# A change to a kernel

A Trainium2 kernel in Tile. Each change is traced through the code before it is run; then its result is given, and at the end why.

## The inputs

From the reference program:

~~~python
D_MODEL = 1024
BATCH = 1
SEQ = 1024
DEPTH = 1
DEC_BATCH = 8
DEC_SEQ = 1
PAST_LEN = 4096
PAGE_SIZE = 128
D_MIX = D_MODEL
W_A = D_MIX // 2
W_B = D_MIX - W_A
DH_A = 64
E_A = 2 * DH_A
H_A = W_A // E_A
G_B = 4
C_B = W_B // G_B
CHUNK = 128
H_M = 4
DH_M = D_MODEL // H_M
N_MEM = 256
D_FF = ((8 * D_MODEL // 3 + 127) // 128) * 128
NB = 32
MAX_DIST = 128
BLOCK_Q = 128
MIX_IN = 3 * W_A + 2 * W_B
LN_EPS = 1e-5
NEG_INF = -1e30
ALPHA = (2 * DEPTH) ** 0.25
BETA = (8 * DEPTH) ** -0.25
kernel_name = 'hymba_diffattn_sgu_macaron_deepnorm_step'
~~~

The reference program's inputs, by name, type and shape:

~~~text
x_prompt: float32 [1, 1024, 1024]
x_sample: float32 [8, 1, 1024]
mem_prompt: float32 [1, 256, 1024]
cache_k: float32 [1, 320, 128, 4, 128]
cache_v: float32 [1, 320, 128, 4, 128]
cache_mem_k: float32 [1, 8, 256, 4, 256]
cache_mem_v: float32 [1, 8, 256, 4, 256]
page_table: int32 [8, 32]
rel_bias: float32 [32, 4]
ln_g: float32 [1, 4, 1024]
ln_b: float32 [1, 4, 1024]
ffn1_w_in: float32 [1, 1024, 5632]
ffn1_w_out: float32 [1, 2816, 1024]
w_mix_in: float32 [1, 1024, 2560]
w_mix_out: float32 [1, 1024, 1024]
lambda_q1: float32 [1, 64]
lambda_k1: float32 [1, 64]
lambda_q2: float32 [1, 64]
lambda_k2: float32 [1, 64]
subln_g: float32 [1, 128]
sgu_ln_g: float32 [1, 512]
sgu_ln_b: float32 [1, 512]
sgu_w: float32 [1, 4, 128, 128]
sgu_b: float32 [1, 4, 128]
xq_w: float32 [1, 1024, 1024]
xkv_w: float32 [1, 1024, 2048]
xo_w: float32 [1, 1024, 1024]
ffn2_w_in: float32 [1, 1024, 5632]
ffn2_w_out: float32 [1, 2816, 1024]
~~~

## The kernel

This version passes the check below. Parts that the changes do not touch are left out, as marked.

~~~python
import math
from contextlib import ExitStack
import concourse.bass as bass
import concourse.tile as tile
from concourse import mybir
from concourse.masks import make_identity
F32 = mybir.dt.float32
F32R = mybir.dt.float32r
I32 = mybir.dt.int32
AF = mybir.ActivationFunctionType
ALU = mybir.AluOpType
AX = mybir.AxisListType
P = 128
D = 1024
KT = 8
SEQ = 1024
# ... lines 17 to 22 stand in the diff
AHEAD = 2
FREE = object()
ALPHA = 2.0 ** 0.25
EPS = 1e-5
NEG = -1e30
class Trunk:
# ... lines 29 to 33 left out
        self.dec, self.dstage, self.credit, self.anchor, self.pe_last = None, 0, 0.0, None, None
        self.rate = [2.6, 1.0, 0.0, 0.0]
        self.cst = self.pool("cst", 1)
        self.wp = self.pool("wp", 1)
        self.slots()
        self.dram = self.pool("scr", 1, space=bass.MemoryType.DRAM)
# ... lines 40 to 42 left out
    def pool(self, name, bufs, ctx=None, **kw):
        return (ctx or self.ctx).enter_context(self.tc.tile_pool(name=name, bufs=bufs, **kw))
    def mm_bank(self, name="mm"):
        return self.psA.tile([P, 512], F32, tag="mm", name=name)
    def dx_bank(self, name="dx"):
        return self.psB.tile([P, 512], F32, tag="dx", name=name)
    def dec_bank(self):
        return self.psD.tile([P, 512], F32, tag="dec", name="dec")
    def split(self, hi, lo, src):
        self.nc.scalar.copy(hi, src)
        self.nc.vector.tensor_tensor(lo, src, hi.bitcast(F32), op=ALU.subtract)
    def spawn(self, gen):
        self.bg.append(gen)
        return gen
    def chain(self, prev, gen):
        def run():
            while prev in self.bg and prev not in self.free:
                yield
            for x in gen:
                if x is FREE:
                    self.free.append(me)
                yield
        me = run()
        return self.spawn(me)
    def tick(self, n=1):
        for _ in range(n):
# ... lines 69 to 77 left out
        for _ in range(n):
# ... lines 79 to 92 left out
    def drain(self, *gens):
        for g in gens or list(self.bg):
            for _ in g:
                pass
            if g in self.bg:
                self.bg.remove(g)
    def unit(self, src, kt=KT):
        nc = self.nc
        raw = self.raw()
        pool, bufs = self.wpools[self.wnext % len(self.wpools)]
        self.wnext += 1
        wh = pool.tile([P, D], F32R, tag="wh", bufs=bufs, name="wh")
        wl = pool.tile([P, D], F32R, tag="wl", bufs=bufs, name="wl")
        dst = raw.rearrange("p (k c) -> p k c", k=kt) if kt > 1 else raw
# ... lines 107 to 109 left out
    def slots(self, extra=None, n=0):
        self.wpools = [(self.wp, NW)] * NW + [(extra, n)] * n
        self.wnext = 0
    def col_unit(self, w, c0):
        return self.unit(w[:, c0:c0 + P].rearrange("(k p) c -> p k c", p=P))
    def row_unit(self, w, r0):
        return self.unit(w[r0:r0 + P, :], kt=1)
    def proj(self, ps, w, xh, xl, first=0):
        mm = self.nc.tensor.matmul
        wh, wl = w
        for i in range(KT):
            k = (first + i) % KT
            ks = slice(k * P, (k + 1) * P)
            mm(ps, wh[:, ks], xh[:, k], start=(i == 0), stop=False)
            mm(ps, wh[:, ks], xl[:, k], start=False, stop=False)
            self.pe_last = mm(ps, wl[:, ks], xh[:, k], start=False, stop=(i == KT - 1))
            if i % 4 == 3:
                self.beat(12 * xh.shape[2])
    def constants(self):
        nc, cst = self.nc, self.cst
        self.ident = cst.tile([P, P], F32, name="ident")
# ... lines 131 to 137 left out
        self.gsub = cst.tile([P, 1], F32, name="gsub")
        self.neglam = cst.tile([P, 1], F32, name="neglam")
        self.lncol = cst.tile([P, 64], F32, name="lncol")
    def raw(self):
        return self.wp.tile([P, D], F32, tag="raw", bufs=2, name="raw")
# ... lines 143 to 145 left out
        rows = t[:64, :P]
        nc.sync.dma_start(rows[0:32], a["ln_g"].rearrange("o l (k p) -> (o l k) p", p=P))
        nc.sync.dma_start(rows[32:64], a["ln_b"].rearrange("o l (k p) -> (o l k) p", p=P))
        ps = self.dx_bank()
        nc.tensor.transpose(ps[:, :64], rows, self.ident[:64, :64])
        nc.sync.dma_start(self.gsub, a["subln_g"].rearrange("o p -> p o"))
        nc.vector.tensor_scalar(self.gsub, self.gsub, 0.8, None, op0=ALU.mult)
# ... lines 153 to 171 left out
        ps = self.dx_bank()
# ... lines 173 to 184 left out
    def rstd(self, out, var, eps, pool, scale=1.0):
        nc = self.nc
        n, w = out.shape
        ve = pool.tile([P, w], F32, tag="ve", bufs=2, name="ve")[:n]
        t = pool.tile([P, w], F32, tag="vt", bufs=2, name="vt")[:n]
        nc.vector.tensor_scalar(ve, var, scale, eps, op0=ALU.mult, op1=ALU.add)
        nc.vector.tensor_scalar(out.bitcast(I32), ve.bitcast(I32), -0.5, float(0x5F3759DF), op0=ALU.mult, op1=ALU.add)
        s = 1.0
        for _ in range(3):
            if w == 1:
                nc.vector.scalar_tensor_tensor(t, out, ve, out, op0=ALU.mult, op1=ALU.mult)
            else:
                nc.vector.tensor_tensor(t, out, out, op=ALU.mult)
                nc.vector.tensor_tensor(t, t, ve, op=ALU.mult)
            nc.vector.scalar_tensor_tensor(out, t, -3.0 * s * s, out, op0=ALU.add, op1=ALU.mult)
            s = -2.0 * s * s * s
        nc.vector.tensor_scalar(out, out, 1.0 / s, None, op0=ALU.mult)
    def layer_norm(self, y, l, eps, pool, hi, lo, post=None, nsub=2):
# ... lines 203 to 216 left out
        for s, t1 in zip(subs, t1s):
# ... lines 218 to 220 left out
            nc.vector.tensor_tensor(ys, ys, ps.unsqueeze(1).to_broadcast([P, KT, w]), op=ALU.subtract)
            t2 = pool.tile([P, 4, w], F32, tag="t2", bufs=1, name="t2")
            nc.scalar.activation(t1, ys[:, 0:4], AF.Square)
            nc.scalar.activation(t2, ys[:, 4:8], AF.Square)
            nc.vector.tensor_tensor(t1, t1, t2, op=ALU.add)
# ... lines 226 to 239 stand in the diff
        for i, t0 in enumerate(cols):
            u = 2 * P - t0 if i == 2 else 0
            nc.tensor.matmul(ps[:, t0 + u:t0 + P], self.ones, dg[:, i, u:], start=True, stop=True)
        rb = ps.unsqueeze(1).to_broadcast([P, 4, n])
        for k0 in (0, 4):
            ks = slice(k0, k0 + 4)
# ... lines 246 to 259 left out
        for step in range(2):
# ... lines 261 to 275 left out
        for cols, op in ((slice(l * KT, l * KT + KT), ALU.mult), (slice(32 + l * KT, 32 + l * KT + KT), ALU.add)):
# ... lines 277 to 288 left out
        mm = nc.tensor.matmul
# ... lines 290 to 294 left out
        xs = a["x_sample"].rearrange("i o c -> (i o) c")
# ... lines 296 to 299 left out
        ps = self.dec_bank()
# ... lines 301 to 304 left out
        w_in, w_out = a["ffn1_w_in"][0], a["ffn1_w_out"][0]
# ... lines 306 to 325 left out
        ps = self.dec_bank()
# ... lines 327 to 336 left out
        ps = self.dec_bank()
        for hh in range(2):
# ... lines 339 to 341 left out
        for hh in range(2):
# ... lines 343 to 347 left out
        R = dk.tile([P, 5, P], F32, name="R")
# ... lines 349 to 369 left out
        pt = dk.tile([P, ND], I32, name="pt")
        src = a["page_table"]
# ... lines 372 to 376 left out
        nc.vector.tensor_scalar(pt, pt, 6, None, op0=ALU.logical_shift_left)
# ... lines 378 to 415 left out
        ps = self.dec_bank()
# ... lines 417 to 422 left out
        ps = self.dec_bank()[:, :64]
# ... lines 424 to 430 left out
        ps = self.dec_bank()[:, :64]
        mm(ps, self.ones, m, start=True, stop=True)
# ... lines 433 to 451 left out
        st = dk.tile([ND, 6], F32, name="dst")
        mv = dk.tile([ND, 2], F32, name="dmv")
# ... lines 454 to 467 left out
        ps = self.dec_bank()
# ... lines 469 to 472 left out
    def dec_out(self, src, k0, pool):
        nc = self.nc
        oh = pool.tile([P, 4, ND], F32R, tag="doh", bufs=1, name="doh")
# ... lines 476 to 482 stand in the diff
        q = nc.gpsimd
        pages = a["cache_v"].rearrange("o g (a b) h e -> (o g a) (b h e)", b=2)
        vo = dv.tile([P, 512], F32, name="vo")
        for s in range(ND):
            if s % 4 == 0:
                ps = self.dec_bank()
            cs = slice((s % 4) * P, (s % 4 + 1) * P)
            vn = dv.tile([1, 512], F32, tag="vnew", bufs=1, name="vnew")
            q.dma_start(vn, self.rows[2, s:s + 1, :])
            for rr in range(16):
                st = self.dec_stage()
# ... lines 494 to 520 left out
        ps = self.dec_bank()
# ... lines 522 to 533 left out
    def ffn(self, w_in, w_out, XH, XL, A, sl, groups, gp, ready, after, order=CHUNKS, before=None, rows=None):
# ... lines 535 to 537 left out
        def hidden(wab, c, G, f):
            s = sl[c]
            n = s.stop - s.start
            pa = self.mm_bank()[:, :n]
            self.proj(pa, wab[0], XH[c][:, :, s], XL[c][:, :, s])
            pb = self.mm_bank()[:, :n]
            self.proj(pb, wab[1], XH[c][:, :, s], XL[c][:, :, s])
            g = gp.tile([P, CH], F32, tag="g", bufs=2, name="g")[:, :n]
            nc.scalar.activation(g, pa, AF.Silu)
            self.anchor = nc.vector.tensor_tensor(g, g, pb, op=ALU.mult)
            gh = gp.tile([P, CH], F32R, tag="gh", name="gh")[:, :n]
            gl = gp.tile([P, CH], F32R, tag="gl", name="gl")[:, :n]
            self.split(gh, gl, g)
            G[f, c] = (gh, gl)
            self.tick()
            self.tick()
# ... lines 554 to 576 left out
        for gi, gn in enumerate(groups):
            fs = list(range(f0, f0 + gn))
            f0 += gn
            G = {}
# ... lines 581 to 632 left out
    def bcast(self, dst, src):
        self.nc.sync.dma_start(dst, src.to_broadcast(list(dst.shape)))
# ... lines 635 to 646 left out
        ps = self.mm_bank()
# ... lines 648 to 654 left out
    def proj_group(self, units, XH, XL, sl, evac, ready=None, after=None, order=CHUNKS, first=0):
# ... lines 656 to 666 left out
    def sgu_tile(self, j, sp):
# ... lines 668 to 672 left out
        ps = self.mm_bank()
        for g in range(4):
            nc.tensor.transpose(ps[:, g * P:(g + 1) * P], v[:, g], self.ident)
        st = sp.tile([P, 6], F32, tag="st", bufs=2, name="st")
        mv = sp.tile([P, 2], F32, tag="mv", bufs=2, name="mv")
# ... lines 678 to 687 left out
        ps = self.mm_bank()
        for g in range(4):
            gs = slice(g * P, (g + 1) * P)
            nc.tensor.matmul(ps[:, gs], vn[:, gs], self.sgw[:, gs], start=True, stop=True)
        o = sp.tile([P, 512], F32, tag="sgx", bufs=2, name="sgo")
        nc.vector.tensor_tensor(o, ps, self.sB, op=ALU.add)
        ov = o.rearrange("p (g t) -> p g t", g=4)
        nc.vector.tensor_tensor(ov, ov, u, op=ALU.mult)
        oh = sp.tile([P, 512], F32R, tag="oh", bufs=1, name="oh")
# ... lines 697 to 703 stand in the diff
        return [self.col_unit(w, 1536 + g * P) for g in range(g0, g1)]
    def gate_evac(self, pool, g0, sl, tok, then=None):
        def evac(i, c, ps):
            n = sl[c].stop - sl[c].start
            u = pool.tile([P, CH], F32, tag="gu", bufs=2, name="gu")[:, :n]
# ... lines 709 to 717 left out
    def mix_in(self, XH, XL, sl, tok):
        nc, a = self.nc, self.a
        w = a["w_mix_in"][0]
        kp = self.pool("kqv", 1, self.c2, reuse_waits="tile")
        cs = ExitStack()
        sp = self.pool("sgu", 1, cs, reuse_waits="tile")
        done, tiles = [0], [self.spawn(self.sgu_constants(sp))]
# ... lines 725 to 751 left out
        for h in range(4):
# ... lines 753 to 756 left out
            for kind, c0 in kinds:
# ... lines 758 to 768 left out
                if h == 1 and kind == "v":
                    self.drain(*tiles)
                    cs.close()
                    self.mp = self.pool("mem", 1, self.cm, side="right", reuse_waits="tile")
                    self.memkv = self.mem_kv(self.mp)
                    self.fill(4)
        self.drain()
# ... lines 776 to 779 left out
        self.mv = [self.dram.tile([2, P, D], F32, name="mv" + x) for x in "hl"]
# ... lines 781 to 824 left out
    def attention(self, aq, at):
        nc = self.nc
        mm = nc.tensor.matmul
# ... lines 828 to 903 left out
        def out(h, i, o, ms):
            r = at.tile([P, 4], F32, tag="ro", bufs=2, name="ro")
            self.rstd(r, ms, EPS, at, 1.0 / P)
            nc.vector.tensor_tensor(o, o, r.unsqueeze(2).to_broadcast([P, 4, P]), op=ALU.mult)
            for _ in range(8 if h < 3 or i < 4 else 4):
                yield
# ... lines 910 to 930 stand in the diff
        for x in range(n + 4):
            if x < n:
                h, i = steps[x]
                S[x] = scores(T[h], h, i)
# ... lines 935 to 943 stand in the diff
            self.tick()
            self.beat(4096)
# ... lines 946 to 951 left out
            if 0 <= x - 3 < n:
# ... lines 953 to 956 left out
                values(T[h], i, W.pop(x - 3), S.pop(x - 3)[1], o, ms)
                if i % 4 == 3:
                    self.spawn(out(h, i, o, ms))
            self.tick()
# ... lines 961 to 1006 stand in the diff
                with self.tc.issue_after(self.last_load.ins):
                    load_o(c)
# ... lines 1009 to 1044 stand in the diff
        cd.close()
        return ready, order
    def kv_unit(self, h):
        pool, bufs = self.wpools[self.wnext % len(self.wpools)]
        self.wnext += 1
        t = []
        for tag, src in (("wh", [m[2 * h:2 * h + 2].rearrange("k p m -> p k m") for m in self.mk]),
                         ("wl", [m[:, :, h * 256:(h + 1) * 256].rearrange("t p e -> p t e") for m in self.mv])):
# ... lines 1053 to 1058 left out
    def cross_attend(self, xp, kvs, order):
        nc = self.nc
        mm = nc.tensor.matmul
        XH, XL = self.XH, self.XL
        def scores(h, c, t0, n):
            kv = kvs[h]
            ps = self.mm_bank("xs")[:n, :256]
            ts = slice(t0, t0 + n)
            for kt in range(2):
                qh, ql = XH[c][:, 2 * h + kt, ts], XL[c][:, 2 * h + kt, ts]
                mm(ps, qh, kv[0][:, kt], start=(kt == 0), stop=False)
                mm(ps, qh, kv[1][:, kt], start=False, stop=False)
                mm(ps, ql, kv[0][:, kt], start=False, stop=(kt == 1))
            mx = xp.tile([P, 1], F32, tag="xm", bufs=6, name="xm")[:n]
            sm = xp.tile([P, 1], F32, tag="xsum", bufs=6, name="xsum")[:n]
            p = xp.tile([P, 256], F32, tag="xp", bufs=6, name="xp")[:n]
# ... lines 1075 to 1097 stand in the diff
                for t in range(2):
                    mm(ps, kv[2][:, t, es], pt[0][:, t, s], start=(t == 0), stop=False)
                    mm(ps, kv[2][:, t, es], pt[1][:, t, s], start=False, stop=False)
                    mm(ps, kv[3][:, t, es], pt[0][:, t, s], start=False, stop=(t == 1))
                self.split(XH[c][:, 2 * h + e, s], XL[c][:, 2 * h + e, s], ps)
        steps = [(h, c) for h in range(4) for c in order]
        n = len(steps)
        S, W = {}, {}
# ... lines 1106 to 1113 stand in the diff
            if 0 <= x - 2:
                values(*steps[x - 2], W.pop(x - 2))
    def decode_cross(self, xp, qd, oh, ol):
        nc, a = self.nc, self.a
        mm = nc.tensor.matmul
        q = nc.gpsimd
        rows = self.dram.tile([2, ND, D], F32, name="xrows")
        rt = xp.tile([ND, D], F32, tag="drow", bufs=1, name="drow")
        for hh in range(2):
# ... lines 1123 to 1129 left out
        def stage(name, s, r):
            st = xp.tile([P, D], F32, tag="xst", bufs=3, name="xst")
# ... lines 1132 to 1147 left out
        ps = self.dec_bank()
# ... lines 1149 to 1154 left out
        ps = self.dec_bank()[:, :32]
# ... lines 1156 to 1161 left out
        ps = self.dec_bank()[:, :32]
        mm(ps, self.ones, m, start=True, stop=True)
# ... lines 1164 to 1167 left out
        for s in range(ND):
            if s % 2 == 0:
                ps = self.dec_bank()
            cs = slice((s % 2) * 256, (s % 2 + 1) * 256)
            for r in range(2):
                st = stage("cache_mem_v", s, r)
# ... lines 1174 to 1183 left out
        rt = xp.tile([ND, D], F32, tag="drow", bufs=1, name="drow")
        q.dma_start(rt, rows[1])
        yield
# ... lines 1187 to 1245 stand in the diff
        self.x1s = self.dram.tile([KT, P, SEQ], F32, name="x1s")
        self.OHs = self.dram.tile([KT, P, SEQ + ND], F32, name="OHs")
        self.OLs = self.dram.tile([KT, P, SEQ + ND], F32, name="OLs")
        self.scr = {x: self.dram.tile([4, P, SEQ], F32, name="scr_" + x) for x in ("qh", "ql", "kh", "kl", "v")}
        self.rows = self.dram.tile([5, ND, 512], F32, name="rows")
        self.us = self.dram.tile([8, P, SEQ], F32, name="us")
        self.dvo = self.dram.tile([ND, 4, P], F32, name="dvo")
        self.x1d = self.cst.tile([P, KT, ND], F32, name="x1d")
# ... lines 1254 to 1257 left out
        FS = {c: slice(0, CH) for c in CHUNKS}
# ... lines 1259 to 1261 left out
        if self.stop == "dec":
            self.dec = self.decode()
            self.dec_until(2)
            self.dv2 = self.pool("dv2", 1, cd, side="right", reuse_waits="tile")
# ... lines 1266 to 1271 left out
        self.dec = self.decode()
        with ExitStack() as cx:
# ... lines 1274 to 1278 left out
            with ExitStack() as c1:
# ... lines 1280 to 1308 left out
                norm = {}
                lnp = []
                def before():
                    self.dec_until(2)
                    self.dv2 = self.pool("dv2", 1, cd, side="right", reuse_waits="tile")
                    lnp.append(self.pool("lnp", 1, c1, side="right", reuse_waits="tile"))
                def after(c):
                    s = PS[c]
                    n = s.stop - s.start
                    def post():
                        nc.sync.dma_start(self.x1s[:, :, TOK[c]:TOK[c] + n].rearrange("k p t -> p k t"), A[c][:, :, s])
                    norm[c] = self.chain(norm.get(c - 1), self.layer_norm(
                        A[c][:, :, s], 0, 4 * EPS, lnp[0], XH[c][:, :, s], XL[c][:, :, s], post))
                    self.drain(norm[c])
                self.ffn(a["ffn1_w_in"][0], a["ffn1_w_out"][0], XH, XL, A, PS, [2] * 11, gp, load, after, before=before)
                cg.close()
                up = self.pool("ux", 1, c1, reuse_waits="tile")
# ... lines 1326 to 1334 stand in the diff
            self.rate[2] = 0.0
            self.attention(aq, at)
            self.drain()
            self.fill(64)
# ... lines 1339 to 1377 stand in the diff
    msk = np.zeros((4, 384), np.float32)
    for i in range(384):
# ... lines 1380 to 1410 left out
~~~

## The check

Each version is built for the chip and then run in the instruction-level simulator with its race detector on. The run must end, and the outputs must be finite and agree with the reference within bounds. A version can fail by a data race, a semaphore race, a deadlock, NaN or inf, wrong values, a read of memory that it has not written, or a refusal by the build. The simulator fills memory that was never written with NaN and refuses most reads of bytes that still belong to an earlier tile. Tile gives a tile its slot at its first write; tiles of one tag take their slots in the order in which the code first writes them, while other ready work may be reordered; a deadlock over slots is found when the kernel is built.

## Change 1, to the kernel above

~~~diff
--- before.py
+++ after.py
@@ -17,6 +17,8 @@
 ND = 8
 CH = 344
 CHUNKS = (0, 1, 2)
+CE = 264
+WE = {0: 264, 1: 256, 2: 256, 3: 256}
 D_FF = 2816
 NF = D_FF // P
 NW = 5
@@ -226,14 +228,14 @@
             nc.vector.tensor_tensor(t1[:, 0:2], t1[:, 0:2], t1[:, 2:4], op=ALU.add)
             nc.vector.tensor_tensor(s2[:, s], t1[:, 0], t1[:, 1], op=ALU.add)
         yield
-        cols = [0, P, n - P]
+        cols = [0, P, n - P][:2 if n == 2 * P else 3]
         ps = self.dx_bank()
         for i, t0 in enumerate(cols):
             nc.tensor.matmul(ps[:, i:i + 1], s2[:, t0:t0 + P], self.ones_d[:, 0:1], start=True, stop=True)
-        r = pool.tile([P, 3], F32, tag="rs", bufs=1, name="rs")
-        self.rstd(r, ps[:, :3], eps, pool)
+        r = pool.tile([P, 3], F32, tag="rs", bufs=1, name="rs")[:, :len(cols)]
+        self.rstd(r, ps[:, :len(cols)], eps, pool)
         dg = pool.tile([P, 3, P], F32, tag="dg", bufs=1, name="dg")
-        for i in range(3):
+        for i in range(len(cols)):
             nc.vector.tensor_scalar(dg[:, i], self.ident, r[:, i:i + 1], None, op0=ALU.mult)
         yield FREE
         ps = self.dx_bank()[:, :n]
@@ -476,7 +478,7 @@
         ol = pool.tile([P, 4, ND], F32R, tag="dol", bufs=1, name="dol")
         self.split(oh, ol, src)
         for dst, x in ((self.OHs, oh), (self.OLs, ol)):
-            nc.gpsimd.dma_start(dst[k0:k0 + 4, :, :ND].rearrange("g p i -> p g i"), x.bitcast(F32))
+            nc.gpsimd.dma_start(dst[k0:k0 + 4, :, SEQ:].rearrange("g p i -> p g i"), x.bitcast(F32))
     def decode_values(self):
         nc, a, dv = self.nc, self.a, self.dv2
         mm = nc.tensor.matmul
@@ -697,7 +699,7 @@
         ol = sp.tile([P, 512], F32R, tag="ol", bufs=1, name="ol")
         self.split(oh, ol, o)
         for dst, src in ((self.OHs, oh), (self.OLs, ol)):
-            nc.sync.dma_start(dst[4:8, :, ND + j * P:ND + (j + 1) * P].rearrange("g p t -> p g t"),
+            nc.sync.dma_start(dst[4:8, :, j * P:(j + 1) * P].rearrange("g p t -> p g t"),
                               src.bitcast(F32).rearrange("p (g t) -> p g t", g=4))
     def gate_units(self, g0, g1):
         w = self.a["w_mix_in"][0]
@@ -910,21 +912,19 @@
             ps = self.dx_bank()
             for k in range(4):
                 nc.tensor.transpose(ps[:, k * P:(k + 1) * P], o[:, k], self.ident)
-            t0 = ND + (i - 3) * P
-            u, v = max(t0, CH), min(t0 + 512, 2 * CH)
-            src = ps[:, u - t0:v - t0]
-            hi = self.XH[1][:, h, u - CH:v - CH]
-            nc.scalar.mul(hi, src, self.gsub)
-            nc.vector.scalar_tensor_tensor(self.XL[1][:, h, u - CH:v - CH], src, self.gsub, hi.bitcast(F32),
-                                           op0=ALU.mult, op1=ALU.subtract)
-            u, v = (t0, u) if u > t0 else (v, t0 + 512)
-            src = ps[:, u - t0:v - t0]
-            oh = at.tile([P, CH], F32R, tag="oh", bufs=1, name="oh")[:, :v - u]
-            ol = at.tile([P, CH], F32R, tag="ol", bufs=1, name="ol")[:, :v - u]
-            nc.scalar.mul(oh, src, self.gsub)
-            nc.vector.scalar_tensor_tensor(ol, src, self.gsub, oh.bitcast(F32), op0=ALU.mult, op1=ALU.subtract)
-            nc.sync.dma_start(self.OHs[h, :, u:v], oh.bitcast(F32))
-            nc.sync.dma_start(self.OLs[h, :, u:v], ol.bitcast(F32))
+            t0 = (i - 3) * P
+            if t0 == 0:
+                hi = self.XH[1][:, h, :256]
+                nc.scalar.mul(hi, ps[:, 256:], self.gsub)
+                nc.vector.scalar_tensor_tensor(self.XL[1][:, h, :256], ps[:, 256:], self.gsub, hi.bitcast(F32),
+                                               op0=ALU.mult, op1=ALU.subtract)
+            n = 256 if t0 == 0 else 512
+            oh = at.tile([P, 512], F32R, tag="oh", bufs=1, name="oh")[:, :n]
+            ol = at.tile([P, 512], F32R, tag="ol", bufs=1, name="ol")[:, :n]
+            nc.scalar.mul(oh, ps[:, :n], self.gsub)
+            nc.vector.scalar_tensor_tensor(ol, ps[:, :n], self.gsub, oh.bitcast(F32), op0=ALU.mult, op1=ALU.subtract)
+            nc.sync.dma_start(self.OHs[h, :, t0:t0 + n], oh.bitcast(F32))
+            nc.sync.dma_start(self.OLs[h, :, t0:t0 + n], ol.bitcast(F32))
         steps = [(h, i) for h in range(4) for i in range(8)]
         n = len(steps)
         T, S, W = {0: load(0)}, {}, {}
@@ -935,9 +935,9 @@
                 if i == 1 and h + 1 < 4:
                     T[h + 1] = load(h + 1)
             if x == 30:
-                cs = slice(CH, 2 * CH)
-                nc.sync.dma_start(self.XH[1][:, 4:].bitcast(F32), self.OHs[4:, :, cs].rearrange("k p t -> p k t"))
-                nc.sync.dma_start(self.XL[1][:, 4:].bitcast(F32), self.OLs[4:, :, cs].rearrange("k p t -> p k t"))
+                cs = slice(256, 512)
+                nc.sync.dma_start(self.XH[1][:, 4:, :256].bitcast(F32), self.OHs[4:, :, cs].rearrange("k p t -> p k t"))
+                nc.sync.dma_start(self.XL[1][:, 4:, :256].bitcast(F32), self.OLs[4:, :, cs].rearrange("k p t -> p k t"))
             if x == 4:
                 self.pinned = True
                 self.rate[2] = 2.0
@@ -961,46 +961,50 @@
     def cross(self):
         nc, a = self.nc, self.a
         XH, XL, A = self.XH, self.XL, self.A
-        FS = {c: slice(0, CH) for c in CHUNKS}
+        FS = {c: slice(0, WE[c]) for c in WE}
         def load_o(c):
-            cs = slice(c * CH, (c + 1) * CH)
             for ks in (slice(4, 8), slice(0, 4)):
-                nc.sync.dma_start(XH[c][:, ks].bitcast(F32), self.OHs[ks, :, cs].rearrange("k p t -> p k t"))
-                nc.sync.dma_start(XL[c][:, ks].bitcast(F32), self.OLs[ks, :, cs].rearrange("k p t -> p k t"))
+                for X, O in ((XH, self.OHs), (XL, self.OLs)):
+                    for u, v in ((0, 256), (256, CE))[:1 if c else 2]:
+                        w = c * 256 if u == 0 else SEQ
+                        nc.sync.dma_start(X[c][:, ks, u:v].bitcast(F32), O[ks, :, w:w + v - u].rearrange("k p t -> p k t"))
         def load_x(c):
-            u = max(0, c * CH - ND)
-            v = (c + 1) * CH - ND
             for ks in (slice(0, 2), slice(2, 8)):
-                nc.sync.dma_start(A[c][:, ks, CH - (v - u):], self.x1s[ks, :, u:v].rearrange("k p t -> p k t"))
+                nc.sync.dma_start(A[c][:, ks, :256], self.x1s[ks, :, c * 256:(c + 1) * 256].rearrange("k p t -> p k t"))
             if c == 0:
-                nc.vector.tensor_copy(A[0][:, :, :ND], self.x1d)
+                nc.vector.tensor_copy(A[0][:, :, 256:], self.x1d)
         def residual(d0):
             def evac(i, c, ps):
-                acc = A[c][:, d0 + i]
+                acc = A[c][:, d0 + i, :WE[c]]
                 nc.vector.scalar_tensor_tensor(acc, acc, ALPHA, ps, op0=ALU.mult, op1=ALU.add)
             return evac
-        def norms(l, order, lnp, post=None):
+        def norms(l, order, lnp, post):
             norm = {}
             def after(c):
                 ci = order.index(c)
                 prev = norm[order[ci - 1]] if ci else None
-                norm[c] = self.chain(prev, self.layer_norm(A[c], l, EPS, lnp, XH[c], XL[c], post and post(c)))
+                s = FS[c]
+                norm[c] = self.chain(prev, self.layer_norm(A[c][:, :, s], l, EPS, lnp, XH[c][:, :, s], XL[c][:, :, s],
+                                                           lambda: post(c)))
                 self.drain(norm[c])
             return after, lambda c: self.drain(norm[c])
         def units(w):
             return [self.col_unit(w, d * P) for d in range(KT)]
+        def spill(dst, *which):
+            def post(c):
+                if c in which:
+                    nc.sync.dma_start(dst[c, :, :, :WE[c]], A[c][:, :, :WE[c]])
+            return post
         qd = self.pp.tile([P, KT, ND], F32, name="qd")
-        xs = {c: self.dram.tile([KT, P, CH], F32, name=f"x2s{c}") for c in (1, 0)}
-        order = (1, 0, 2)
+        xs = self.dram.tile([2, P, KT, CE], F32, name="x2s")
+        order = (1, 0, 2, 3)
         cd = ExitStack()
         with ExitStack() as cx:
             xd = self.pool("xdec", 1, cd, reuse_waits="tile")
             lnp = self.pool("ln1", 1, cx, reuse_waits="tile")
             wx = self.pool("wx1", 1, cx, reuse_waits="tile")
             self.slots(wx, KT - NW)
-            def spill(c):
-                return lambda: c in xs and nc.sync.dma_start(xs[c].rearrange("k p t -> p k t"), A[c])
-            after, ready = norms(1, order, lnp, spill)
+            after, ready = norms(1, order, lnp, spill(xs, 0, 1))
             load_x(1)
             un = units(a["w_mix_out"][0])
             for c in order[1:]:
@@ -1009,36 +1013,38 @@
                     load_x(c)
             self.proj_group(un, XH, XL, FS, residual(0), after=after, order=order, first=4)
             QH, QL, dec = {}, {}, []
-            place = {1: (self.p3, "B1", "B0"), 0: (self.pp, "YH1", "YL1"), 2: (self.p3, "YH0", "YL0")}
+            place = {1: (self.p3, "B1", "B0"), 0: (self.pp, "YH1", "YL1"), 2: (self.p3, "YH0", "YL0"),
+                     3: (self.p3, "YH2", "YL2")}
             def again(pool, dt, tag):
-                return pool.tile([P, KT, CH], dt, tag=tag, bufs=1, name=tag)
+                return pool.tile([P, KT, CE], dt, tag=tag, bufs=1, name=tag)
             def query(i, c, ps):
                 if i == 0:
                     pool, hi, lo = place[c]
                     QH[c], QL[c] = again(pool, F32R, hi), again(pool, F32R, lo)
-                qh, ql = QH[c][:, i], QL[c][:, i]
+                qh, ql = QH[c][:, i, :WE[c]], QL[c][:, i, :WE[c]]
                 nc.scalar.mul(qh, ps, 1.0 / 16.0)
                 nc.vector.scalar_tensor_tensor(ql, ps, 1.0 / 16.0, qh.bitcast(F32), op0=ALU.mult, op1=ALU.subtract)
                 if c == 0:
-                    nc.vector.tensor_tensor(qd[:, i], qh[:, :ND].bitcast(F32), ql[:, :ND].bitcast(F32), op=ALU.add)
+                    nc.vector.tensor_tensor(qd[:, i], qh[:, 256:].bitcast(F32), ql[:, 256:].bitcast(F32), op=ALU.add)
                     if i == KT - 1:
-                        dec.append(self.spawn(self.decode_cross(xd, qd, QH[0], QL[0])))
+                        dec.append(self.spawn(self.decode_cross(xd, qd, QH[0][:, :, 256:], QL[0][:, :, 256:])))
             self.proj_group(units(a["xq_w"][0]), XH, XL, FS, query, ready=ready, order=order)
             self.slots()
             kv = [self.kv_unit(h) for h in range(4)]
-            A[1], A[0] = again(self.p3, F32, "YH2"), again(self.p3, F32, "YL2")
+            A[1], A[0] = again(self.p3, F32, "YH3"), again(self.p3, F32, "YL3")
             for c in (1, 0):
-                nc.sync.dma_start(A[c], xs[c].rearrange("k p t -> p k t"))
+                nc.sync.dma_start(A[c][:, :, :WE[c]], xs[c, :, :, :WE[c]])
         XH, XL = self.XH, self.XL = QH, QL
         wx = self.pool("wx2", 1, cd, reuse_waits="tile")
         with ExitStack() as cx:
             self.cross_attend(self.pool("xat", 1, cx, reuse_waits="tile"), kv, order)
-        order = (1, 2, 0)
+        order = (1, 2, 3, 0)
         lnp = self.lnp = self.pool("ln2", 1, self.c3, side="right", reuse_waits="tile")
         wx3 = self.pool("wx3", 1, cd, reuse_waits="tile")
         self.slots(wx, 2)
         self.wpools = [(self.wp, NW), (wx, 2), (wx, 2)] + [(self.wp, NW)] * (NW - 1) + [(wx3, 1)]
-        after, ready = norms(2, order, lnp)
+        self.x3s = self.dram.tile([4, P, KT, CE], F32, name="x3s")
+        after, ready = norms(2, order, lnp, spill(self.x3s, *WE))
         self.proj_group(units(a["xo_w"][0]), XH, XL, FS, residual(0), after=after, order=order,
                         ready=lambda c: self.drain(dec[0]) if c == 0 else None)
         self.slots()
@@ -1075,23 +1081,22 @@
             nc.vector.tensor_reduce(mx, ps, axis=AX.X, op=ALU.max, negate=True)
             nc.scalar.activation(p, ps, AF.Exp, bias=mx, accum_out=sm)
             nc.vector.reciprocal(sm, sm)
-            if t0 < 2 * P:
+            if t0 == 0:
                 nc.vector.tensor_scalar(p, p, sm, None, op0=ALU.mult)
             else:
                 nc.scalar.mul(p, p, sm)
             return p, t0, n
         def flip(tiles):
-            pt = [xp.tile([P, 2, CH], F32R, tag=f"pt{i}", bufs=2, name="pt") for i in range(2)]
-            t0 = tiles[0][1]
+            pt = [xp.tile([P, 2, 256], F32R, tag=f"pt{i}", bufs=2, name="pt") for i in range(2)]
+            ps = self.dx_bank("xf")
             for t in range(2):
-                ps = self.dx_bank("xf")
                 for p, u, n in tiles:
-                    nc.tensor.transpose(ps[:, u - t0:u - t0 + n], p[:, t * P:(t + 1) * P], self.ident[:n, :n])
-                self.split(pt[0][:, t, t0:], pt[1][:, t, t0:], ps[:, :CH - t0])
+                    nc.tensor.transpose(ps[:, t * 256 + u:t * 256 + u + n], p[:, t * P:(t + 1) * P], self.ident)
+            self.split(pt[0], pt[1], ps.rearrange("p (t n) -> p t n", t=2))
             return pt
         def values(h, c, pt):
             kv = kvs[h]
-            s = slice(ND if c == 0 else 0, CH)
+            s = slice(0, 256)
             for e in range(2):
                 es = slice(e * P, (e + 1) * P)
                 ps = self.mm_bank("xo")[:, :s.stop - s.start]
@@ -1106,8 +1111,8 @@
         for x in range(n + 2):
             if x < n:
                 h, c = steps[x]
-                S[x] = [scores(h, c, t0, min(P, CH - t0)) for t0 in range(ND if c == 0 else 0, CH, P)]
-            if x % 3 < 2:
+                S[x] = [scores(h, c, t0, min(P, CH - t0)) for t0 in (0, P)]
+            if x % 2 == 0:
                 self.tick()
             if 0 <= x - 1 < n:
                 W[x - 1] = flip(S.pop(x - 1))
@@ -1187,59 +1192,241 @@
         ps = self.dec_bank()
         for k in range(KT):
             nc.tensor.transpose(ps[:, k * ND:(k + 1) * ND], rt[:, k * P:(k + 1) * P], self.ident[:ND, :ND])
-        self.split(oh[:, :, :ND], ol[:, :, :ND], ps[:, :KT * ND].rearrange("p (k i) -> p k i", k=KT))
-    def last_norm(self, c, yp, more=()):
+        self.split(oh, ol, ps[:, :KT * ND].rearrange("p (k i) -> p k i", k=KT))
+    def bank(self):
+        i = self.nbank = (getattr(self, "nbank", -1) + 1) % 8
+        return self.mm_bank() if i < 5 else self.dx_bank() if i < 7 else self.dec_bank()
+    def slot(self):
+        pool, bufs = self.wpools[self.wnext % len(self.wpools)]
+        self.wnext += 1
+        return [pool.tile([P, D], F32R, tag=t, bufs=bufs, name=t) for t in ("wh", "wl")]
+    def half_in(self, ready, order, cX):
+        nc, a, XH, XL, A = self.nc, self.a, self.XH, self.XL, self.A
+        w_in = a["ffn2_w_in"][0]
+        self.gs = self.dram.tile([4, NF, P, CE], F32, name="gs")
+        th = self.pool("th", 1, cX, reuse_waits="tile")
+        wf = self.pool("wf", 1, cX, reuse_waits="tile")
+        g1 = self.pool("gq", 1, cX, reuse_waits="tile")
+        self.slots(wf, 1)
+        K0, K1 = slice(0, 4), slice(4, 8)
+        def temp(tag, n, bufs):
+            return (g1 if tag == "p1" else gp).tile([P, CE], F32, tag=tag, bufs=bufs, name=tag)[:, :n]
+        def store(g, c, f):
+            nc.gpsimd.dma_start(self.gs[c, f, :, :WE[c]], g[:, :WE[c]])
+        def whole(wab, c, f):
+            n = WE[c]
+            banks = []
+            for w in wab:
+                banks.append(self.bank()[:, :n])
+                self.proj(banks[-1], w, XH[c][:, :, :n], XL[c][:, :, :n])
+            g = temp("p1", n, 4)
+            nc.scalar.activation(g, banks[0], AF.Silu)
+            nc.vector.tensor_tensor(g, g, banks[1], op=ALU.mult)
+            store(g, c, f)
+        def blocks(ca, cb, n):
+            def sub(o, x, y):
+                nc.vector.tensor_tensor(o, x, y, op=ALU.subtract)
+            b11, b21, b12, b22 = [A[c][:, k, :n] for c in (ca, cb) for k in (K0, K1)]
+            B = {1: (XH[ca][:, K0, :n], XL[ca][:, K0, :n]), 2: (XH[ca][:, K1, :n], XL[ca][:, K1, :n]),
+                 3: (XH[cb][:, K1, :n], XL[cb][:, K1, :n])}
+            hi = [XH[cb][:, K0, :n], XL[cb][:, K0, :n]]
+            hi += [th.tile([P, 4, CE], F32R, name=f"th{i}{ca}")[:, :, :n] for i in range(2)]
+            if not lanes:
+                lo = [th.tile([P, 4, CE], F32R, name=f"tl{i}")[:, :, :n] for i in range(4)]
+            else:
+                lo = [self.p3.tile([P, KT, CE], F32R, tag=x, bufs=1, name="tl" + x) for x in ("YH3", "B2")]
+                lo = [x[:, k, :n] for x in lo for k in (K0, K1)]
+            for i, (h, (o, x, y)) in enumerate(zip(hi, ((b11, b12, b11), (b12, b22, b12), (b22, b22, b11),
+                                                        (b21, b21, b22)))):
+                sub(o, x, y)
+                nc.scalar.copy(h, o)
+            for i, h, l, t in zip((5, 7, 6, 4), hi, lo, (b11, b12, b22, b21)):
+                sub(l, t, h.bitcast(F32))
+                B[i] = (h, l)
+            return ca, cb, n, B
+        def pair(tag):
+            x = self.p3.tile([P, KT * CE], F32, tag=tag, bufs=1, name="pair")
+            return x[:, :D], x[:, D:2 * D]
+        def weights(f):
+            if f % 2:
+                ra, rb = self.raw(), self.raw()
+            else:
+                ra, rb = pair("B3")
+            for r, c0 in ((ra, f * P), (rb, D_FF + f * P)):
+                nc.sync.dma_start(r.rearrange("p (k c) -> p k c", k=KT),
+                                  w_in[:, c0:c0 + P].rearrange("(k p) c -> p k c", p=P))
+            sa, sb = pair("YL3")
+            L, R = slice(0, 512), slice(512, D)
+            W = {}
+            for i, src in (((1, 2), ra), ((6, 5), sa), ((7, 3), sb), ((None, 4), rb)):
+                if src is sa:
+                    nc.vector.tensor_tensor(sa[:, R], rb[:, L], rb[:, R], op=ALU.add)
+                    nc.vector.tensor_tensor(sa[:, L], sa[:, R], ra[:, L], op=ALU.subtract)
+                if src is sb:
+                    nc.vector.tensor_tensor(sb[:, L], ra[:, L], rb[:, L], op=ALU.subtract)
+                    nc.vector.tensor_tensor(sb[:, R], ra[:, R], sa[:, L], op=ALU.subtract)
+                wh, wl = self.slot()
+                u = slice(0 if i[0] else 512, D)
+                self.split(wh[:, u], wl[:, u], src[:, u])
+                for j, x in zip(i, (L, R)):
+                    W[j] = wh[:, x], wl[:, x]
+            return W
+        def step(f, lanes):
+            W = weights(f)
+            T = [{} for _ in lanes]
+            add = nc.vector.tensor_tensor
+            def run(i):
+                for t, (ca, cb, n, B) in zip(T, lanes):
+                    ps = self.bank()[:, :n]
+                    w, b = W[i], B[i]
+                    for k in range(4):
+                        ks = slice(k * P, (k + 1) * P)
+                        nc.tensor.matmul(ps, w[0][:, ks], b[0][:, k], start=(k == 0), stop=False)
+                        nc.tensor.matmul(ps, w[0][:, ks], b[1][:, k], start=False, stop=False)
+                        nc.tensor.matmul(ps, w[1][:, ks], b[0][:, k], start=False, stop=(k == 3))
+                    yield t, ps, ca, cb, n
+            for t, ps, ca, cb, n in run(1):
+                t["p1"] = temp("p1", n, 4)
+                nc.scalar.copy(t["p1"], ps)
+            for t, ps, ca, cb, n in run(6):
+                t["u2"] = temp("u2", n, 4)
+                add(t["u2"], t["p1"], ps, op=ALU.add)
+            for t, ps, ca, cb, n in run(2):
+                add(t["p1"], t["p1"], ps, op=ALU.add)
+                nc.scalar.activation(t["p1"], t["p1"], AF.Silu)
+            for t, ps, ca, cb, n in run(7):
+                t["u3"] = temp("u3", n, 3)
+                add(t["u3"], t["u2"], ps, op=ALU.add)
+            for t, ps, ca, cb, n in run(5):
+                t["b2"] = temp("b2", n, 3)
+                add(t["b2"], t["u3"], ps, op=ALU.add)
+                add(t["u2"], t["u2"], ps, op=ALU.add)
+            for t, ps, ca, cb, n in run(3):
+                add(t["u2"], t["u2"], ps, op=ALU.add)
+                nc.scalar.activation(t["u2"], t["u2"], AF.Silu)
+                add(t["u2"], t["u2"], t["b2"], op=ALU.mult)
+                store(t["u2"], cb, f)
+            for t, ps, ca, cb, n in run(4):
+                add(t["u3"], t["u3"], ps, op=ALU.add)
+                add(t["p1"], t["p1"], t["u3"], op=ALU.mult)
+                store(t["p1"], ca, f)
+        ws = [[self.col_unit(w_in, f * P), self.col_unit(w_in, D_FF + f * P)] for f in range(2)]
+        lanes = []
+        for c in order:
+            ready(c)
+            if c == 3:
+                lanes.append(blocks(1, 2, 256))
+                nc.vector.memset(A[3][:, :, 256:], 0.0)
+                for x in (XH, XL):
+                    nc.vector.tensor_copy(x[3][:, 4:, 256:], A[3][:, 4:, 256:])
+            for f, w in enumerate(ws):
+                whole(w, c, f)
+        self.drain()
+        self.c3.close()
+        lanes.append(blocks(0, 3, CE))
+        gp = self.pool("gr", 1, cX, reuse_waits="tile")
+        for f in range(2, NF):
+            step(f, lanes)
+    def half_out(self):
         nc, a = self.nc, self.a
-        A = self.A[c]
-        y = a["y_prompt"][0]
-        cols = [(t0, min(P, CH - t0)) for t0 in range(0, CH, P)]
-        mv = yp.tile([P, 3, 2], F32, tag="ymv", bufs=2, name="ymv")
-        r = yp.tile([P, 3], F32, tag="yr", bufs=2, name="yr")
-        nc.vector.memset(mv[:, 2], 1.0)
-        rows = []
-        def scaled(i):
-            t0, n = cols[i]
-            o = rows[i]
-            nc.vector.scalar_tensor_tensor(o[:n], o[:n], r[:n, i:i + 1], self.by[:n], op0=ALU.mult, op1=ALU.add)
-            t = c * CH + t0 - ND
-            if t < 0:
-                nc.sync.dma_start(a["y_sample"].rearrange("i o c -> (i o) c"), o[:ND])
-                nc.sync.dma_start(y[0:t + n], o[ND:n])
-            else:
-                nc.sync.dma_start(y[t:t + n], o[:n])
-        for i, (t0, n) in enumerate(cols):
-            banks = []
-            st = yp.tile([P, 2, 6], F32, tag="yst", bufs=2, name="yst")
-            for hh in range(2):
-                ps = self.mm_bank("y") if more else self.dx_bank("y")
-                for k in range(4):
-                    x, out = A[:, hh * 4 + k, t0:t0 + n], ps[:n, k * P:(k + 1) * P]
-                    if more:
-                        nc.tensor.matmul(out, x, self.ident, start=(k == 0), stop=False)
-                    else:
-                        nc.tensor.transpose(out, x, self.ident)
-                for j, ((wh, wl), (gh, gl)) in enumerate(more):
-                    ds, ts = slice(hh * 512, (hh + 1) * 512), slice(t0, t0 + n)
-                    nc.tensor.matmul(ps[:n], gh[:, ts], wh[:, ds], start=False, stop=False)
-                    nc.tensor.matmul(ps[:n], gh[:, ts], wl[:, ds], start=False, stop=False)
-                    nc.tensor.matmul(ps[:n], gl[:, ts], wh[:, ds], start=False, stop=(j == len(more) - 1))
-                nc.vector.bn_stats(st[:n, hh], ps[:n])
-                banks.append(ps)
-            nc.vector.bn_aggr(mv[:n, i], st[:n])
-            o = self.raw() if more and i < 2 else yp.tile([P, D], F32, tag="yo", bufs=5, name="yo")
-            rows.append(o)
-            for hh in range(2):
-                ds = slice(hh * 512, (hh + 1) * 512)
-                nc.vector.scalar_tensor_tensor(o[:n, ds], banks[hh][:n], mv[:n, i, 0:1], self.gy[:n, ds],
-                                               op0=ALU.subtract, op1=ALU.mult)
-            if more:
-                self.rstd(r[:n, i:i + 1], mv[:n, i, 1:2], 4 * EPS, yp)
-                scaled(i)
-            yield
-        if not more:
-            self.rstd(r, mv[:, :, 1], 4 * EPS, yp)
-            for i in range(3):
-                scaled(i)
+        mm = nc.tensor.matmul
+        w_out = a["ffn2_w_out"][0]
+        with ExitStack() as cx:
+            go = self.pool("go", 1, cx, reuse_waits="tile")
+            wo = self.pool("wo", 1, cx, reuse_waits="tile")
+            ay = self.pool("ay", 1, cx, reuse_waits="tile")
+            yp = self.pool("yp", 1, cx, reuse_waits="tile")
+            self.slots(wo, 3)
+            gy = yp.tile([P, D], F32, name="gy")
+            by = yp.tile([P, D], F32, name="by")
+            def hidden(c, f):
+                n = WE[c]
+                g = go.tile([P, CE], F32, tag="g", bufs=6, name="g")[:, :n]
+                nc.sync.dma_start(g, self.gs[c, f, :, :n])
+                gh = go.tile([P, CE], F32R, tag="gh", bufs=6, name="gh")[:, :n]
+                gl = go.tile([P, CE], F32R, tag="gl", bufs=6, name="gl")[:, :n]
+                self.split(gh, gl, g)
+                return gh, gl
+            def residual(c):
+                A = ay.tile([P, KT, CE], F32, tag="A", bufs=2, name="A")[:, :, :WE[c]]
+                nc.sync.dma_start(A, self.x3s[c, :, :, :WE[c]])
+                nc.scalar.mul(A, A, 2.0 * ALPHA)
+                return A
+            def norm(banks, n, *dst):
+                st = yp.tile([P, 2, 6], F32, tag="yst", bufs=2, name="yst")
+                mv = yp.tile([P, 2], F32, tag="ymv", bufs=2, name="ymv")
+                r = yp.tile([P, 1], F32, tag="yr", bufs=2, name="yr")
+                for hh in range(2):
+                    nc.vector.bn_stats(st[:n, hh], banks[hh][:n])
+                nc.vector.bn_aggr(mv[:n], st[:n])
+                o = yp.tile([P, D], F32, tag="yo", bufs=4, name="yo")
+                for hh in range(2):
+                    ds = slice(hh * 512, (hh + 1) * 512)
+                    nc.vector.scalar_tensor_tensor(o[:n, ds], banks[hh][:n], mv[:n, 0:1], gy[:n, ds],
+                                                   op0=ALU.subtract, op1=ALU.mult)
+                self.rstd(r[:n], mv[:n, 1:2], 4 * EPS, yp)
+                nc.vector.scalar_tensor_tensor(o[:n], o[:n], r[:n], by[:n], op0=ALU.mult, op1=ALU.add)
+                nc.sync.dma_start(dst[0], o[:n])
+            y = a["y_prompt"][0]
+            A = None
+            acc = [self.bank()[:, :WE[0]] for _ in range(KT)]
+            for f in range(NF):
+                wh, wl = self.row_unit(w_out, f * P)
+                gh, gl = hidden(0, f)
+                for d in range(KT):
+                    ds = slice(d * P, (d + 1) * P)
+                    mm(acc[d], wh[:, ds], gh, start=(f == 0), stop=False)
+                    mm(acc[d], wh[:, ds], gl, start=False, stop=False)
+                    mm(acc[d], wl[:, ds], gh, start=False, stop=(f == NF - 1))
+                if f == 2:
+                    A = residual(0)
+                    self.bcast(gy, a["ln_g"][0, 3:4])
+                    self.bcast(by, a["ln_b"][0, 3:4])
+            for d in range(KT):
+                nc.vector.tensor_tensor(A[:, d], A[:, d], acc[d], op=ALU.add)
+            def turned():
+                for t0, n in ((0, P), (P, P), (256, ND)):
+                    banks = []
+                    for hh in range(2):
+                        banks.append(self.dx_bank("y"))
+                        for k in range(4):
+                            nc.tensor.transpose(banks[hh][:n, k * P:(k + 1) * P], A0[:, hh * 4 + k, t0:t0 + n], self.ident)
+                    norm(banks, n, y[t0:t0 + n] if t0 < 256 else a["y_sample"].rearrange("i o c -> (i o) c"))
+                    yield
+            A0, first = A, turned()
+            LATE = 4
+            for c in (1, 2, 3):
+                A = residual(c)
+                if c != 2:
+                    banks = [self.mm_bank("y") for _ in range(4)]
+                else:
+                    banks = [self.mm_bank("y"), self.dec_bank(), self.dx_bank("y"), self.dx_bank("y")]
+                for i in range(2):
+                    for hh in range(2):
+                        for k in range(4):
+                            mm(banks[2 * i + hh][:, k * P:(k + 1) * P], A[:, hh * 4 + k, i * P:(i + 1) * P], self.ident,
+                               start=(k == 0), stop=False)
+                def rows(i, w, g, last):
+                    ts = slice(i * P, (i + 1) * P)
+                    for hh in range(2):
+                        ds, ps = slice(hh * 512, (hh + 1) * 512), banks[2 * i + hh]
+                        mm(ps, g[0][:, ts], w[0][:, ds], start=False, stop=False)
+                        mm(ps, g[0][:, ts], w[1][:, ds], start=False, stop=False)
+                        mm(ps, g[1][:, ts], w[0][:, ds], start=False, stop=last)
+                kept = []
+                for f in range(NF):
+                    w, g = self.row_unit(w_out, f * P), hidden(c, f)
+                    if c == 3 and f >= NF - LATE:
+                        kept.append((w, g))
+                        continue
+                    for i in range(2):
+                        rows(i, w, g, f == NF - 1)
+                    if c == 1 and f >= 2:
+                        next(first, None)
+                for i in range(2):
+                    for j, (w, g) in enumerate(kept):
+                        rows(i, w, g, j == LATE - 1)
+                    norm(banks[2 * i:2 * i + 2], P, y[c * 256 + i * P:c * 256 + (i + 1) * P])
     def run(self):
         nc, a = self.nc, self.a
         self.constants()
@@ -1326,9 +1513,10 @@
                 self.mix_first(XH, XL, PS, TOK, lambda c: self.drain(norm[c]), up)
             with ExitStack() as self.c2:
                 self.mix_in(XH, XL, PS, TOK)
-        self.pp = self.pool("pp", 1, reuse_waits="tile")
-        self.XH = XH = {1: self.pp.tile([P, KT, CH], F32R, tag="YH1", bufs=1, name="YH1")}
-        self.XL = XL = {1: self.pp.tile([P, KT, CH], F32R, tag="YL1", bufs=1, name="YL1")}
+        cX = ExitStack()
+        self.pp = self.pool("pp", 1, cX, reuse_waits="tile")
+        self.XH = XH = {1: self.pp.tile([P, KT, CE], F32R, tag="YH1", bufs=1, name="YH1")}
+        self.XL = XL = {1: self.pp.tile([P, KT, CE], F32R, tag="YL1", bufs=1, name="YL1")}
         with ExitStack() as cx:
             aq = self.pool("attq", 1, cx, reuse_waits="tile")
             at = self.pool("att", 1, cx, reuse_waits="tile")
@@ -1339,39 +1527,18 @@
             self.dec_until(3)
         self.cm.close()
         cd.close()
-        if self.stop == "att":
-            nc.sync.dma_start(a["dbg_o"], self.OHs[0:4, :, 8:])
-            nc.sync.dma_start(a["dbg_ol"], self.OLs[0:4, :, 8:])
-            return
-        p3 = self.p3 = self.pool("p3", 1, reuse_waits="tile")
+        p3 = self.p3 = self.pool("p3", 1, cX, reuse_waits="tile")
         self.A = A = {}
-        for c in (1, 2, 0):
-            A[c] = p3.tile([P, KT, CH], F32, tag=f"B{c}", bufs=1, name=f"B{c}")
+        for c in (1, 0, 2, 3):
+            A[c] = p3.tile([P, KT, CE], F32, tag=f"B{c}", bufs=1, name=f"B{c}")
             if c != 1:
-                XH[c] = p3.tile([P, KT, CH], F32R, tag=f"YH{c}", bufs=1, name=f"YH{c}")
-                XL[c] = p3.tile([P, KT, CH], F32R, tag=f"YL{c}", bufs=1, name=f"YL{c}")
+                XH[c] = p3.tile([P, KT, CE], F32R, tag=f"YH{c}", bufs=1, name=f"YH{c}")
+                XL[c] = p3.tile([P, KT, CE], F32R, tag=f"YL{c}", bufs=1, name=f"YL{c}")
         self.c3 = ExitStack()
         ready, order = self.cross()
-        XH, XL = self.XH, self.XL
-        gp = self.pool("gq", 6, reuse_waits="tile")
-        wf = self.pool("wf", 1, reuse_waits="tile")
-        self.slots(wf, 1)
-        yps, cy = [], ExitStack()
-        def before():
-            self.drain()
-            self.c3.close()
-            yp = self.pool("yp", 1, cy, side="right", reuse_waits="tile")
-            yps.append(yp)
-            self.gy = yp.tile([P, D], F32, name="gy")
-            self.by = yp.tile([P, D], F32, name="by")
-            self.bcast(self.gy, a["ln_g"][0, 3:4])
-            self.bcast(self.by, a["ln_b"][0, 3:4])
-        def after(c):
-            self.drain(self.last_norm(c, yps[0]))
-        self.ffn(a["ffn2_w_in"][0], a["ffn2_w_out"][0], XH, XL, A, FS, [2] * 11, gp, ready, after, order,
-                 rows=lambda c, more: self.drain(self.last_norm(c, yps[0], more)), before=before)
-        self.drain()
-        cy.close()
+        self.half_in(ready, order, cX)
+        cX.close()
+        self.half_out()
 def rel_constants():
     import numpy as np
     sel = np.zeros((32, 384), np.float32)
~~~

### Trace

1. Hunks in order.
   - Constants `CE`, `WE`.
   - `layer_norm`: two or three column groups; `r`, `dg`.
   - `dec_out`, `sgu_tile`: decode columns of `OHs`/`OLs` move to `SEQ:`, prompt to `0:SEQ`.
   - `out` and the load at `x == 30`: `XH[1]`, `XL[1]`, tags `oh`, `ol`.
   - `cross`: four chunks, `place`, `xs`, `x3s`, tags `B*`, `YH*`, `YL*`.
   - `cross_attend`: 256-column tiles, one bank per `flip`.
   - `decode_cross`: the slice is taken by the caller.
   - `last_norm` goes; `bank`, `slot`, `half_in`, `half_out` come, with DRAM `gs` and pools `th`, `wf`, `gq`, `gr`, `go`, `wo`, `ay`, `yp`.
   - `run`: pools under `cX`, four chunks.

2. `layer_norm`. For n=264, `cols` is [0,128,136]; the third has u = 256-136 = 120, so it fills ps 256:264. For n=256, `cols` is [0,128], filling 0:256. For n=344 it is [0,128,216], u=40, as before. `self.rstd(r, ps[:, :len(cols)], ...)` takes its width from `out.shape`, so `r[:, 2]` is neither written nor read at width 2.

3. `OHs` layout. `sgu_tile` j=0..7 writes `j * P:(j + 1) * P`, all of 0:1024 for k 4..7. `out` at i=3 has t0=0: bank columns 256:512 go to `XH[1][:, h, :256]`, columns 0:256 to DRAM. At i=7, t0=512 and n=512. Nobody writes DRAM 256:512 for k 0..3; is it read? `load_o` runs for `order[1:]` = 0,2,3, reading 0:256, 512:768, 768:1024. Chunk 1 reads only k 4..7 at `cs = slice(256, 512)`, which `sgu_tile` wrote. Decode columns come from `SEQ:` for c=0 alone, written by `dec_out`. Closed.

4. Slot reuse in `cross`. `place` puts Q1 in `B1`/`B0`, Q0 in `YH1`/`YL1`, Q2 in `YH0`/`YL0`, Q3 in `YH2`/`YL2`. Is A[0] alive when Q1 first writes `B0`? `after` ends with `self.drain(norm[c])`, so the norm and its post, `nc.sync.dma_start(dst[c, ...` for c 0 and 1, are traced before the query group. Each later chunk takes the tiles of the chunk before it in (1,0,2,3). The loop of `proj_group` is left out. A[1], A[0] then take `YH3`, `YL3`, whose XH[3], XL[3] were last read by the query projections, and are reloaded from `xs`. A[2], A[3] stay in `B2`, `B3`.

5. `cross_attend`. Scores run at t0 = 0 and 128, `min(P, CH - t0)` = 128 both times, so `self.ident` unsliced fits. `flip` fills t*256+u, u in {0,128}: all 512 columns, then one split. `values` writes `[0:256]`; for c=0, 256:264 comes from `decode_cross`, drained before `xo_w` chunk 0. `qd` reads `qh[:, 256:]`, eight columns since WE[0]=264.

6. Block product algebra. Put a11,a12 = halves of `ra`, a21,a22 = halves of `rb`. `sa` R = a21+a22 = S1, `sa` L = S1-a11 = S2, `sb` L = a11-a21 = S3, `sb` R = a12-S2 = S4. Keys: 1:a11, 2:a12, 6:S2, 5:S1, 7:S3, 3:S4, 4:a22. `W[None]` is unwritten on its left half, but no `run(None)` exists.

7. Right side. In place: b11 becomes b12-b11 = T1; b12 becomes b22-b12 = T3; b22 becomes b22-T1 = T2; b21 becomes b21-T2. The third subtraction needs the new b11 and the old b22, which it has; the second ran before b22 changed. Keys (5,7,6,4) pair with T1,T3,T2,b21-T2. B[3] is the old b22 held in XH[cb] K1, while T1 and T3 overwrite only K0.

8. `step`. p1=P1; u2=P1+P6; p1+P2 = C11, silu. u3=u2+P7; b2=u3+P5 = C22; u2+P5+P3 = C12, silu, times b2, stored to cb. u3 plus a22(b21-T2) = C21, times C11, stored to ca. The sign of the fourth product is folded into b21-T2. Gate and linear halves match chunks ca and cb. Closed.

9. Does overwriting XH[cb] K0 damage another reader? `blocks(1, 2, 256)` runs when c==3; `whole` for chunks 1 and 2 was traced earlier in (1,2,3,0). `blocks(0, 3, CE)` follows the whole loop. A[1..3] are changed only after the `x3s` post, since `ready(c)` has drained the norm; A[0] likewise.

10. Width 264 on chunk 3, which has 256 columns. `nc.vector.memset(A[3][:, :, 256:], 0.0)` gives A; `tensor_copy(x[3][:, 4:, 256:], ...)` gives XH/XL K1; K0 is written at full n by the split of T1 and T3. No NaN column is read. `store` saves only `[:, :WE[c]]`.

11. Late tile reuse: `lo` for `blocks(0, 3, CE)` takes `YH3` (A[1]) and `B2` (A[2]), both last read by `blocks(1, 2, 256)`. `pair("B3")` and `pair("YL3")` take A[3] and A[0] after `blocks(0, 3, CE)`. 2112 columns hold two D=1024 halves. No later access to the old tiles exists; `half_out` reads `x3s`.

12. Slots: four `slot()` calls per f over 5+1 slots; a step's four weight pairs are all traced before its products, and the next step waits only on earlier readers. `raw` needs two at odd f, bufs 2. u3 and b2 have three slots for two lanes; each releases inside its own step. `temp` names `gp` only when the tag is not "p1", and the first such call follows the assignment.

13. Space in `half_in`. wp: 5·8192+2·4096 = 49,152. pp: 2·8448+256 = 17,152. p3: 10·8448 = 84,480. th: 8·4224 = 33,792. wf 8,192. gq 4,224. gr 10·1056 = 10,560. Sum 207,552 against about 212,800, leaving about 5,200 for `cst`. Its printed tiles are ident 512, x1d 256, lncol 256 and narrow columns; ones and others are partly left out. Before `gr`, ln2 takes its place, with about 15,800 shared with `cst`; t1, t2, s2, dg come near 9 KiB. The exact total cannot be formed.

14. `half_out` banks. Eight consecutive `bank()` calls take five mm, two dx and one dec whatever `nbank` holds; the pool counts are left out. Chunk 1 takes four mm while `turned` uses dx; chunk 2 takes one mm, dec and two dx, after `turned` ended at f=4; chunk 3 takes four mm. No holder waits for its own later bank.

15. Accumulation: the identity matmuls use start at k==0 only. By the Trainium skill's PSUM page that clears the bits of the whole bank, so k=1..3 overwrite their columns, and the F32R rows then add on all 512. The last flag falls on f=21 or the last kept item. For c=0 each `acc[d]` owns a bank.

16. Coverage and lifetimes. `gs` has f=0,1 from `whole` and 2..21 from `step`, all four chunks. `kept` holds 4 of 8 weight slots and 4 of 6 `gh`. `ay` has two slots: A0 is last read in chunk 1, before residual(2). `turned` at t0=256 transposes 8 columns to `[:8]`. The residual factor 2·ALPHA fits `4 * EPS` with undivided FFN sums.

17. No fault follows from the printed lines. The riskiest access is the 264-wide read of chunk 3, closed by the memset and two copies of step 10. What remains is the tight sum of step 13 and the hidden pool sizes. The forecast is a pass, with a build refusal for space as the main alternative.

Verdict before the run: it passes the check (chance of passing: 79 in 100).

### Result

The version passed the check. It also gave the right result on a Trainium2 chip.

## Why change 1 passed

A near version deadlocked:

~~~text
DeadlockException: Deadlock detected!
Tile pair_21035 (needed by I-21036, InstDMACopy from kernel.py::1256) is waiting for a slot of tag 'B3' of pool 'p3' (bufs=1); all of that tag's slots are held by B3_16049.
Tile raw_21726 (needed by I-21728, InstDMACopy from kernel.py::1256) is waiting for a slot of tag 'raw' (without tag= or offset=, a tile's tag is its name) of pool 'wp' (bufs=2); all of that tag's slots are held by raw_21265, raw_21266.
Tile tl1_21016 (needed by I-21028, InstTensorTensor from kernel.py::1228) is waiting for a slot of tag 'B1' of pool 'p3' (bufs=1); all of that tag's slots are held by B1_17306.
[cut]
~~~

From that version to this one (the hunks that bear on the fault; one other is left out):

~~~diff
--- before.py
+++ after.py
@@ -1235,6 +1235,6 @@
                 lo = [th.tile([P, 4, CE], F32R, name=f"tl{i}")[:, :, :n] for i in range(4)]
             else:
-                lo = [self.p3.tile([P, KT, CE], F32R, tag=f"B{x}", bufs=1, name=f"tl{x}")[:, k, :n]
-                      for x in (1, 2) for k in (K0, K1)]
+                lo = [self.p3.tile([P, KT, CE], F32R, tag=x, bufs=1, name="tl" + x) for x in ("YH3", "B2")]
+                lo = [x[:, k, :n] for x in lo for k in (K0, K1)]
             for i, (h, (o, x, y)) in enumerate(zip(hi, ((b11, b12, b11), (b12, b22, b12), (b22, b22, b11),
                                                         (b21, b21, b22)))):
@@ -1256,5 +1256,5 @@
                 nc.sync.dma_start(r.rearrange("p (k c) -> p k c", k=KT),
                                   w_in[:, c0:c0 + P].rearrange("(k p) c -> p k c", p=P))
-            sa, sb = pair("B0")
+            sa, sb = pair("YL3")
             L, R = slice(0, 512), slice(512, D)
             W = {}
~~~

The easiest place to break is tag reuse in `half_in`. `query` puts `QH[1]`, `QL[1]` in `B1`, `B0`, and these become `XH[1]`, `XL[1]`. `blocks(1, 2, 256)` keeps them in `B[1]`, `B[2]`, read by `step` up to the last f.

The passing version takes `("YH3", "B2")` and `pair("YL3")`. Those slots hold `A[1]`, `A[2]` and `A[0]`, finished once the `blocks` calls have read them. It also makes one tile per tag and slices it by `K0`, `K1`.

The near version took `B1` for `tl1`. The message names the holder, `B1_17306`, which is likely `QH[1]`. Its release needs the last products, and these need the lo parts: a cycle. `B3_16049`, likely `A[3]`, is held because the blocked subtractions read it, so `pair("B3")` waits. The `raw` wait is likely downstream.

By the code, two more faults stood behind it: two live `tl` tiles per tag at bufs=1, and `pair("B0")` over `XL[1]` (neither isolated by a run).

The rule comes from code and message: a tile on a one-slot tag waits until every access of the holder, read or write, has finished.

The trace in hindsight. The forecast was right. Step 11 decided it, with step 4's map of tags to chunks: `YH3`, `B2`, `B3` and `YL3` hold only finished `A` tiles. It did not spell out that `B1` and `B0` stay live as `XH[1]` and `XL[1]`, the contrast the near version exposes. Recounted: 207,552 bytes and about 5,200 left in step 13; 2112 columns; six weight slots in `half_in` and eight in `half_out`; `turned` finishing its work at f=4. Step 4 rested on the left-out loop of `proj_group`, step 13 on unseen `cst` tiles, step 14 on unseen bank counts. The pass settles that space and banks suffice and that the tag order can be scheduled; the chip run also gave the right result.

To carry over. When a change reuses one-slot tags for new tiles, map each tag to its latest holder, including aliases such as `XH = QH`, and check that no access of the holder, read or write, depends on the new tile. Count the live tiles a comprehension creates per tag.
